# A change to a kernel

A Trainium2 kernel in raw Bass. Each change is traced through the code before it is run; then its result is given, and at the end why.

## The inputs

From the reference program:

~~~python
D_MODEL = 1024
BATCH = 1
SEQ = 512
DEPTH = 2
MIX_WIDTH = D_MODEL
A_WIDTH = MIX_WIDTH // 2
B_WIDTH = MIX_WIDTH - A_WIDTH
A_HEADS = 4
A_V_HEAD = A_WIDTH // A_HEADS
A_QK_HEAD = A_V_HEAD // 2
B_HEAD = 64
B_Q_HEADS = B_WIDTH // B_HEAD
B_KV_HEADS = 2
B_REP = B_Q_HEADS // B_KV_HEADS
GRID_W = 64
ROPE_THETA = 10000.0
NUM_BUCKETS = 32
MAX_DISTANCE = 128
Q_BLOCK = 128
EPS = 1e-6
SPLIT_SIZES = [A_WIDTH, A_WIDTH, A_WIDTH, A_WIDTH,
               B_WIDTH, B_KV_HEADS * B_HEAD, B_KV_HEADS * B_HEAD, B_WIDTH]
IN_COLS = sum(SPLIT_SIZES)
SPLIT_POINTS = [int(v) for v in np.cumsum(SPLIT_SIZES)[:-1]]
N_META = 16
BLOCK = 128
A_HEADS_2 = 8
A_HEAD_DIM = 64
IDX_HEADS = 8
IDX_DIM = 64
TOPK_MAX = 256
N_BUCKETS = 32
B_HEADS = 4
B_QK_DIM = 128
B_V_DIM = 256
ROPE_BASE = 10000.0
C_HEADS = 16
C_HEAD_DIM = 64
D_FF = 2816
CONV_WIDTH = 3
A_Q = A_HEADS_2 * A_HEAD_DIM
A_IQ = IDX_HEADS * IDX_DIM
B_QK = B_HEADS * B_QK_DIM
B_V = B_HEADS * B_V_DIM
EVEN_OUT = A_Q + B_V
def setup_inputs(seed=0):
    out = dict(first_inputs(seed))
    for name, value in second_inputs(seed + 1).items():
        if name != "x":
            out[name + "_2"] = value
    return out
def setup_inputs(seed=0):
    import zlib
    import numpy as np
    out = dict(_drawn_inputs(seed))
    spreads = {}
    factors = {'q_norm_g': 7.156,
     'k_norm_g': 6.982,
     'even_gn_gain_2': 3.692,
     'ffn_conv_b_2': 8.0,
     'rel_bias_2': 3.351}
    for name, (base, spread) in spreads.items():
        noise = np.random.default_rng([zlib.crc32(name.encode()), seed]).standard_normal(out[name].shape)
        drawn = base * np.exp(spread * noise) if base else spread * noise
        out[name] = __import__('jax').numpy.asarray(drawn.astype(out[name].dtype))
    for name, factor in factors.items():
        out[name] = (out[name] * factor).astype(out[name].dtype)
    return out
~~~

## The kernel

This version passes the check below. Parts that the changes do not touch are left out, as marked.

~~~python
import math
from contextlib import ExitStack
import numpy as np
import concourse.bass as bass
from concourse import mybir
F32 = mybir.dt.float32
F32R = mybir.dt.float32r
ACT = mybir.ActivationFunctionType
ALU = mybir.AluOpType
AX = mybir.AxisListType
P = 128
D = 1024
KD = D // P
SEQ = 512
NB1 = SEQ // P
META = 16
TOK = META + SEQ
NB2 = -(-TOK // P)
# ... lines 19 to 22 left out
A_HEADS, A_DV, A_DQK = 4, 128, 64
# ... lines 24 to 32 left out
R_HEADS, R_DK, R_DV = 4, 128, 256
# ... lines 34 to 38 left out
FF_CHUNKS = D_FF // P
FF_HALF = FF_CHUNKS // 2
NEVER = -1e30
OUT_OF_RANKING = -3.0e38
TAKEN = -3.2e38
N_GAINS = 9
COUNT_START = 8
PANEL = 2048
STEP = 16
SLOT = PANEL + KD * STEP
# ... lines 49 to 58 stand in the diff
    def at(self, n):
        return self.base + n
# ... lines 61 to 88 left out
    before = (n[:, None] < n[None, :]).astype(f)
    from_key_on = (n[:, None] >= n[None, :]).astype(f)
    flip = eye[::-1].copy()
    square = np.stack([eye, may_see, (may_see - 1) * f(-OUT_OF_RANKING), (may_see - 1) * f(-8 * NEVER), before,
                       from_key_on, flip], axis=1)
# ... lines 94 to 97 left out
def open_core(nc, ctx, dram):
# ... lines 99 to 101 left out
    def own(name):
        names[name] = names.get(name, -1) + 1
        return f"{name}_{names[name]}" if names[name] else name
    def sb(name, shape, dt=F32, side=None, into=ctx, phase=None):
        size = 4 * math.prod(shape[1:])
        if phase is not None:
            short = (nc.sbuf_top - size - phase if side == "right" else phase - nc.sbuf_base) % PHASE_UNIT
            if short >= ROW_UNIT:
                into.enter_context(nc.sbuf_tensor(own("phase_pad"), [P, short // ROW_UNIT * ROW_UNIT // 4], F32, side=side))
        tile = into.enter_context(nc.sbuf_tensor(own(name), shape, dt, side=side))
        if -(-4 * math.prod(shape[1:]) // ROW_UNIT) % 2:
            into.enter_context(nc.sbuf_tensor(own("row_pad"), [P, ROW_UNIT // 4], F32, side=side))
        return tile
    def ps(name, shape, into=ctx):
        return into.enter_context(nc.psum_tensor(own(name), shape, F32))
    def count(name):
        counter = Count(ctx.enter_context(nc.semaphore(name)))
        c.counters.append(counter)
        return counter
    c.sb, c.ps, c.count = sb, ps, count
    ctx.enter_context(nc.sbuf_tensor("right_pad", [P, ROW_UNIT // 4], F32, side="right"))
    c.hT = sb("hT", [P, KD, TOK])
    c.square = sb("square", [P, 7, P])
# ... lines 125 to 131 stand in the diff
    c.hi = [sb(f"panel_hi{j}", [P, SLOT], F32R, phase=PANEL_PHASE) for j in range(2)]
    c.lo = [sb(f"panel_lo{j}", [P, SLOT], F32R, phase=PANEL_PHASE) for j in range(2)]
    c.landed = [count(f"panel_landed{j}") for j in range(2)]
    c.hi_made, c.lo_made = count("panel_hi_made"), count("panel_lo_made")
# ... lines 136 to 254 left out
    c.panels = Panels(c)
    return c
class Panels:
    def __init__(self, c):
        self.c, self.list, self.landings, self.uses = c, [], [], [0, 0]
    def extend(self, product):
        first = len(self.list)
        for s, seg in enumerate(product.segments):
            for i in range(seg.panels):
                g = len(self.list)
                self.uses[g % 2] += 16 * product.dmas
                before = self.list[-1][3] if self.list else 0
# ... lines 267 to 272 stand in the diff
        product, seg, i, _ = self.list[g]
        if g >= 2:
            sp.wait_ge(self.c.lo_made.sem, COUNT_START + g - 1)
        for out, src in seg.load(raw_view(self.c.raw[g % 2], product), i):
            sp.dma_start(out, src).then_inc(self.c.landed[g % 2].sem, 16)
    def hi(self, act, g):
        if g >= len(self.list):
            return
        c, product = self.c, self.list[g][0]
# ... lines 282 to 305 stand in the diff
    eng.sem_inc(passed.sem, 1)
def stream(c, pe, bank, times, blocks=4):
    for _ in range(times):
        pe.matmul(bank[:, 0:blocks * P], c.eye, c.square[:, 0:blocks, :].rearrange("p a n -> p (a n)"), start=True, stop=True)
class Chain:
    def __init__(self, eng, counter, start=0):
        self.eng, self.counter, self.n = eng, counter, start
    def step(self, ins):
# ... lines 314 to 320 left out
def joining_banks(psum, split):
    if len(split) == 2:
        return (psum[:, 0, 0:split[1] - split[0]],)
# ... lines 324 to 331 stand in the diff
        self.pitch = cols + step
# ... lines 333 to 347 stand in the diff
                done = pe.matmul(banks[b], weight(w, k), a[:, k, u:v], start=(k == 0 and x == 0),
                                 stop=(k == chunks - 1 and x == 2))
    return done
def row_tile(pe, out, at, u, v, w_hi, w_lo, act_hi, act_lo, chunks, before_chunk=None, between=None):
# ... lines 352 to 367 left out
def product_stage(c, product, acts, split, ring, ahead, solo=False):
    nc, panels = c.nc, c.panels
    act_hi, act_lo = acts
    first = product.first
# ... lines 372 to 422 left out
                        if tile[0] == "T":
# ... lines 424 to 429 left out
class Side:
    BANKS = 0
# ... lines 432 to 453 left out
def led_product_stage(c, product, src, tokens, gain, split, update=None, side=None, opened=False, total=None, summed=False, held=None,
                      spread=None):
    nc, panels = c.nc, c.panels
    first = product.first
# ... lines 458 to 461 left out
    own = side.BANKS if side is not None else 0
    width = 2 if wide and tokens > SEQ else 1
    ring = (8 - own) // width
    SUMS, COLUMNS = 6, 7
# ... lines 466 to 479 left out
    with ExitStack() as stage:
# ... lines 481 to 485 left out
        norm = Rstd(c, stage, lambda k: src[:, k, :], tokens, squares=side.room_for_squares() if side is not None else None, total=total, whole=True,
                    spread=wide if spread is None else spread, side=None if held is None else "right", summed=summed, held=held,
                    tree=update.mix if update is not None else None)
        parts = Parts(c, stage if held is None else held, src, tokens, gain, room=whole, side=None if held is None else "right")
# ... lines 490 to 495 left out
        sums, columns = (free[:, 0:tokens], free[:, 1016:1024]) if own else (psum[SUMS][:, 0, :], psum[COLUMNS][:, 0, 504:512])
# ... lines 497 to 521 left out
        with nc.Block() as block:
# ... lines 523 to 609 left out
            def _(pe):
# ... lines 611 to 614 left out
                def tile_at(at):
                    g = next(g for g in range(first, first + n_panels) if at < panels.tiles_before(g + 1) - tile_0)
                    _, seg, _, _ = panels.list[g]
# ... lines 618 to 624 stand in the diff
                            done = pe.matmul(psum[at][:, 0, 0:tokens], tile[1](w, k), a[:, k, 0:tokens], start=begin, stop=end)
# ... lines 626 to 629 left out
                def open_by_chunk():
                    stream(c, pe, psum[SUMS][:, 0], 12, 1)
                    for g in (first, first + 1):
                        pe.wait_ge(c.lo_made.sem, COUNT_START + g + 1)
# ... lines 634 to 652 left out
                    if not wide:
# ... lines 654 to 660 stand in the diff
                if opening:
                    open_by_chunk()
                for g in range(first, first + n_panels):
                    _, seg, i, _ = panels.list[g]
                    w_hi, w_lo = panels.split(pe, g)
# ... lines 666 to 680 left out
                        if tile[0] == "T":
# ... lines 682 to 702 left out
    def __init__(self, c, x, mix):
        self.c, self.x, self.mix = c, x, mix
        self.room = ExitStack()
        self.spread = c.ps("update_spread", [P, SEQ], self.room)
# ... lines 707 to 719 left out
    nc, panels = c.nc, c.panels
    act_hi, act_lo = acts
    mix = update.mix
    first, RING = product.first, 3
# ... lines 724 to 728 left out
        norm = Rstd(c, stage, lambda k: halves(psum[k % RING], SEQ), SEQ, columns=False, spread=update.spread, last_on_pe=True, shape=two)
# ... lines 730 to 764 left out
def load_stage(c, room):
    nc, d = c.nc, c.dram
    with ExitStack() as stage:
# ... lines 768 to 771 left out
        rows = c.sb("line_rows", [P, A2_HEADS], into=stage)
# ... lines 773 to 775 left out
        at = 0
# ... lines 777 to 786 left out
        with nc.Block() as block:
# ... lines 788 to 851 left out
            def _(dve):
                for counter in bumped[1::2]:
                    dve.sem_inc(counter.sem, COUNT_START)
                for b in range(NB1):
                    dve.wait_ge(c.turned.sem, c.turned.at(2 * b + 2))
# ... lines 857 to 863 stand in the diff
                    dve.wait_ge(c.line_made.sem, c.line_made.at(n + 1))
                    dve.tensor_scalar(out, psum_part, 8.0, None, ALU.mult)
            @block.scalar
            def _(act):
                act.dma_start(c.square[:, 0:1, :], d["c_square"][:, 0:1, :]).then_inc(c.eye_landed.sem, 16)
# ... lines 869 to 898 left out
    def __init__(self, c, name, hot_name, heads, table):
        self.c, self.name, self.hot_name, self.heads, self.table = c, name, hot_name, heads, table
        self.stored = c.nc.dram_tensor(f"stored_line_{hot_name}", (heads, table), F32, kind="Internal").ap()
        self.repeated = c.nc.dram_tensor(f"repeated_line_{hot_name}", (P, heads, table), F32, kind="Internal").ap()
        self.parts = [(u, min(u + 512, table)) for u in range(0, table, 512)]
    def room(self, rows, hot, line):
        self.rows, self.hot, self.line = rows, hot, line
# ... lines 906 to 911 left out
    def slide(self, sp, to, width, landed, heads=None):
        u, v = heads or (0, self.heads)
        rows = bass.AP(self.repeated.tensor, P - 1 + u * self.table, [[self.heads * self.table - 1, P], [self.table, v - u], [1, width]])
# ... lines 915 to 923 left out
def turn_stage(c, src, chunks, tiles, rows_of_last, plain=None, parts=None, scale=None, product=None):
    nc = c.nc
    tokens = (tiles - 1) * P + rows_of_last
# ... lines 927 to 980 left out
        rows = [c.sb(f"out_rows{n}", [P, 512], into=stage) for n in range(UNITS)]
        root, rstd = (c.sb(f"out_{what}", [P, NB1], into=stage) for what in ("root", "rstd"))
        sums = c.ps("out_sums", [P, 512], stage)
        psum = [c.ps(f"out_turn{j}", [P, 512], stage) for j in range(RING)]
        order = [(half, b) for half in range(2) for b in range(NB1)]
# ... lines 986 to 1032 left out
    at = lambda t, n: t[:, SEQ * n:SEQ * (n + 1)]
    keys, keys_low, query, query_low = [], [], [], []
    for side in (next_panel % 2, 1 - next_panel % 2):
        hi, lo = c.hi[side], c.lo[side]
# ... lines 1037 to 1046 left out
        rows = HEADS_HALVES[h]
# ... lines 1048 to 1050 left out
    for rows in HEADS_HALVES:
# ... lines 1052 to 1054 left out
    rows = HEADS_HALVES[h % 2]
# ... lines 1056 to 1058 left out
def diff_stage(c, cell, y, sliding, neg_lam, lines, late, parts, norm, spare, heads_turn):
    nc, panels = c.nc, c.panels
# ... lines 1061 to 1065 left out
    U = len(units)
# ... lines 1067 to 1070 left out
    w_hi, w_lo = panel_view(c.hi[a_side], late), panel_view(c.lo[a_side], late)
    with ExitStack() as stage:
        at = lambda t, n: t[:, wide * n:wide * (n + 1)]
# ... lines 1074 to 1077 left out
        neg_max, total, inverse = (c.sb(name, [P, 2 * U], into=stage) for name in ("neg_max", "total", "inverse"))
# ... lines 1079 to 1300 left out
def T_tiles():
    return [("T", lambda w, k, u=u: w[:, k, u:u + P]) for u in (0, P)]
def N_tiles(tiles):
    return [("N", t, 0, 256) for t in range(tiles)]
def copy_out(who, eng, out, psum):
    return eng.activation(out, psum, ACT.Copy) if who == "act" else eng.tensor_copy(out, psum)
def columns(weight, start, cols):
    rows = weight.rearrange("(k p) n -> p k n", p=P)
    def load(out, i):
        return [(out, rows[:, :, bass.ds(start + cols * i, cols)])]
    return load
# ... lines 1312 to 1316 left out
def spread_into(tile_of, tokens):
    def take(eng, p, j, psum, norm):
        return eng.tensor_tensor(two(tile_of(p, j)), halves(psum, tokens), two(norm.spread[:]), ALU.mult)
    return take
def scaled_rows_into(tile, cols=256, start=0, func=ACT.Copy):
    def take(eng, p, j, psum, norm):
        return eng.activation(tile()[:, j, bass.ds(start + cols * p, cols)], psum[:, 0, 0:cols], func, scale=norm.rstd[:, j:j + 1])
# ... lines 1324 to 1338 stand in the diff
ROWS1 = 1792
def repeated(vector, times):
    n = vector.shape[0]
    return bass.AP(vector.tensor, vector.offset, [[0, P], [0, times], [1, n]])
class FirstSide(Side):
    TURNED_ROWS = 3
    HEADS = B_HEADS + B_KV
    def __init__(self, c, stage, layer, cell, room, lam_init, neg_lam, sliding):
        self.c, self.layer, self.cell, self.lam_init, self.neg_lam = c, layer, cell, lam_init, neg_lam
        self.sliding = sliding
        n, half = self.HEADS * B_D, self.HEADS * B_D // 2
        self.qk = cell.rows[:, :, BQ:BQ + n]
        self.squares = [room[:, n * j:n * (j + 1)] for j in range(2)]
        self.parts = [[c.sb(f"rope_part{m}{j}", [P, half], into=stage)[:] for m in range(3)] + [room[:, 2 * n + half * j:2 * n + half * (j + 1)]]
                      for j in range(2)]
        self.gains = c.sb("rope_gains", [P, self.HEADS, B_D], into=stage)
        self.angles = c.sb("rope_angles", [P, NB1, 2, B_D // 2], into=stage)
        self.sums, self.root, self.rstd = (c.sb(f"rope_{what}", [P, NB1, self.HEADS], into=stage) for what in ("sums", "root", "rstd"))
        self.vectors = c.sb("lambda_vectors", [P, 4, A_DQK], into=stage)
        self.product = c.sb("lambda_product", [P, A_DQK], into=stage)
        self.dots, self.powers = (c.sb(f"lambda_{what}", [P, 2], into=stage) for what in ("dots", "powers"))
# ... lines 1360 to 1460 left out
        gain = c.sb("subln_gain", [P, A_HEADS, A_DV], into=stage)
        squares = [c.sb(f"subln_squares{j}", [P, A_HEADS * A_DV], into=stage) for j in range(2)]
        sums, log, rstd = (c.sb(f"subln_{what}", [P, NB1, A_HEADS], into=stage) for what in ("sums", "log", "rstd"))
# ... lines 1464 to 1743 left out
    qk, y, spread = shared[:, 0:8 * SEQ], shared[:, 8 * SEQ:12 * SEQ], shared[:, 12 * SEQ:13 * SEQ]
# ... lines 1745 to 1748 left out
    into, late, out = products
    lam_init = 0.8 - 0.6 * math.exp(-0.3 * layer)
    with ExitStack() as layer_tiles:
        cell.rows = c.sb("rows", [P, NB1, ROWS1], into=layer_tiles)
        cell.qk, y, spread, heads_out = shared_first(shared)
        cell.gate = c.sb("gate_columns", [P, KD // 2, SEQ], into=layer_tiles)
# ... lines 1755 to 1766 left out
            y_parts = [c.sb(f"y_{n}", [P, KD, SEQ], F32R, into=stage, phase=Y_PHASES[layer]) for n in ("hi", "lo")]
# ... lines 1768 to 1799 left out
        first = z[:, 1, Stick.BANK:Stick.BANK + META]
# ... lines 1801 to 2140 left out
def joined_product_stage(c, product, first, rest, parts, split, ahead):
    nc, panels = c.nc, c.panels
# ... lines 2143 to 2147 left out
    (seg,) = product.segments
    with ExitStack() as stage:
# ... lines 2150 to 2153 left out
        with nc.Block() as block:
# ... lines 2155 to 2159 left out
            def _(pe):
# ... lines 2161 to 2166 left out
                def opening_tile(w_hi, w_lo):
                    for n, k in enumerate(ORDER):
                        if k < FIRST:
                            pe.wait_ge(c.head_lo.sem, c.head_lo.at(k + 1))
                        else:
# ... lines 2172 to 2178 stand in the diff
                    return done
                for k in range(TURNS):
                    turn_rest(k)
                for m in range(n_panels):
                    w_hi, w_lo = panels.split(pe, opening + m)
# ... lines 2184 to 2203 left out
            def _(dve):
                panels.lo(dve, opening)
                for k in range(REST):
                    dve.wait_ge(c.act_step.sem, c.act_step.at(k + 1))
                    dve.tensor_tensor(parts[1][:, FIRST + k, :], turn[k % TURNS][:, 0:TOK], parts[0][:, FIRST + k, :].bitcast(F32),
                                      ALU.subtract).then_inc(c.turned_out.sem, 1)
# ... lines 2210 to 2224 left out
class IndexSide(Side):
    BANKS = 2
# ... lines 2227 to 2234 left out
    def __init__(self, c, stage, cell, score, best, spare, first_sliding, total):
        self.first_sliding = first_sliding
        self.c, self.cell, self.score, self.best = c, cell, score, best
        self.query = [c.sb(f"index_query{j}", [P, 512], F32R, side="right", into=stage)[:] for j in range(4)]
        self.keys = c.sb("index_keys", [P, TOK], F32R, side="right", into=stage)[:]
        self.keys_low = [c.sb(f"index_keys_low{j}", [P, TOK], F32R, side="right", into=stage)[:] for j in range(2)]
        self.relu = [*spare, total[:, 0:TOK]]
        self.round = 0
        cell.iw_turned = self.relu[2][64:72, :]
# ... lines 2244 to 2252 left out
        first = self.PER_TILE * (at - self.FIRST_SCORED)
# ... lines 2254 to 2288 left out
        at, x, rows = self.place(b), seen(b), self.query[h % 4][:, (b - 1) * P:b * P]
# ... lines 2290 to 2297 left out
        c, rows = self.c, self.HALVES[h % 2]
# ... lines 2299 to 2342 left out
        before = 2 * n * r
# ... lines 2344 to 2367 left out
        for _ in range(self.ROUNDS_BEFORE.get(at, 0)):
# ... lines 2369 to 2411 left out
RQ, RK, RV, RG = 0, 512, 1024, 2048
class RotarySide(Side):
    def __init__(self, c, rows, shared):
        heads, half = 2 * R_HEADS, R_DK // 2
        self.c, self.rows = c, rows
        y = shared_first(shared)[1]
        self.parts = [y[:, m, :].rearrange("p (h n) -> p h n", h=heads) for m in range(4)]
        self.angles = shared[:, 13 * SEQ:13 * SEQ + NB2 * 2 * half].rearrange("p (b a n) -> p b a n", b=NB2, a=2)
# ... lines 2420 to 2438 left out
def retention_stage(c, rows, y, next_panel):
# ... lines 2440 to 2444 left out
    with ExitStack() as stage:
# ... lines 2446 to 2464 left out
        with nc.Block() as block:
# ... lines 2466 to 2590 left out
            def _(pool):
# ... lines 2592 to 2599 left out
                for i in range(H + 2):
                    for b in BLOCKS2:
                        if i < H:
                            pool.tensor_tensor(gate(i, b), gate(i, b), gain[:, R_DV * i:R_DV * (i + 1)], ALU.mult).then_inc(c.gate_weighted.sem, 1)
# ... lines 2604 to 2612 left out
def add_to_h(c, tiles):
    def take(who, eng, p, j, psum):
        h = two(row_of(c.hT, tiles * p + j))
        return eng.tensor_tensor(h, h, halves(psum, TOK), ALU.add)
# ... lines 2617 to 2625 stand in the diff
            dve.tensor_tensor(two(cell.ik[rows]), index[0:64], spread[0:64], ALU.mult)
        return dve.scalar_tensor_tensor(out=two(cell.iw_turned), in0=index[64:72], scalar=float(np.float32(8 ** -0.5)), in1=spread[64:72],
                                        op0=ALU.mult, op1=ALU.mult)
    def take_values(act, p, j, psum, norm):
        pair = cell.values[:, j, 2 * p:2 * p + 2, :].rearrange("p a (s n) -> p a s n", s=3)
        heads = psum[:, 0, 0:256].rearrange("p (a s n) -> p a s n", a=2, s=2)
        for s in range(2):
# ... lines 2633 to 2643 stand in the diff
    retention, selected, out = products
    split = token_split(False)
    with ExitStack() as layer:
        y = shared[:].rearrange("p (b n) -> p b n", b=NB2)
        norm = ExitStack()
        total = c.sb("even_total", [P, NB2 * P], side="right", into=norm)[:]
# ... lines 2650 to 2653 left out
        with ExitStack() as half:
            cell.qk = c.sb("qk", [P, 8, TOK], into=half)
            with ExitStack() as attention:
# ... lines 2657 to 2661 left out
                with ExitStack() as index:
# ... lines 2663 to 2665 left out
                    led_product_stage(c, selected, c.hT, TOK, 4, split, None, IndexSide(c, index, cell, score, best, spare, first_sliding, total), opened=True,
                                      total=total, summed=True)
                norm.close()
                sliding = c.sb("sliding_bias", [P, A2_HEADS - 1, WIDE2], into=attention)
# ... lines 2670 to 2676 stand in the diff
def odd_products(c):
    w_in, w_out = c.dram["odd_w_in_2"][0], c.dram["odd_w_out_2"][0]
    segments = []
# ... lines 2680 to 2688 stand in the diff
              ((1, P, 400, 512), (0, 0, 32, 912)),
# ... lines 2690 to 2707 left out
class OddTile:
    def __init__(self, n, panel, kind, group, j, half, taken_before):
        self.n, self.panel, self.kind, self.group, self.j, self.half = n, panel, kind, group, j, half
        self.taken_before = taken_before
# ... lines 2712 to 2724 left out
def odd_stage(c, into, q, taken, ahead):
# ... lines 2726 to 2730 left out
    H, GROUP, PER_GROUP = S_HEADS, 4, 13
# ... lines 2732 to 2751 left out
    with ExitStack() as stage:
# ... lines 2753 to 2796 left out
        with nc.Block() as block:
# ... lines 2798 to 2949 left out
            def _(pool):
# ... lines 2951 to 2978 left out
                for h in range(-2, H):
# ... lines 2980 to 2985 left out
                    if new < H:
                        pool.wait_ge(c.plus_hi.sem, c.plus_hi.at(2 * new + 2))
                        after_last(c.plus_lo_pool, new + 1)
                        pool.tensor_tensor(Stick.of(plus_lo[new % 2], 1), Stick.of(soft, 1),
                                           Stick.of(plus_hi[new % 2], 1).bitcast(F32), ALU.subtract).then_inc(c.plus_lo_pool.sem, 1)
            @block.tensor
            def _(pe):
# ... lines 2993 to 2999 left out
                def run(tile):
# ... lines 3001 to 3006 left out
                    w_hi, w_lo = split
                    out = bank_of(tile)
# ... lines 3009 to 3015 stand in the diff
                                done = pe.matmul(out[:, 0:256], a[:, chunk, at:at + P], w[:, chunk, :], start=begin, stop=end,
# ... lines 3017 to 3111 left out
        counter.base += H
    c.y_hi.base += H + 1
# ... lines 3114 to 3120 stand in the diff
    return ahead
def ahead_of_ffn(c, stage, layer):
    raised, *squares = (c.sb(name, [P, TOK], side="right", into=stage)[:] for name in ("raised0", "squares0", "squares1"))
    return Ahead(c, stage, 6 + layer, "right", raised, squares, False)
def ffn_products(c, layer):
    up, gate = (c.dram[n][layer].rearrange("(k p) n -> p k n", p=P) for n in ("ffn_w_up_2", "ffn_w_gate_2"))
    down = c.dram["ffn_w_down_2"][layer].rearrange("(k p) n -> p k n", p=P)
    products = []
    for half in range(2):
# ... lines 3130 to 3132 left out
            return [(out[:, :, 0:P], gate[:, :, at]), (out[:, :, P:2 * P], up[:, :, at])]
# ... lines 3134 to 3145 stand in the diff
            squares, total = [], tree[:, 0, :] if total is None else total
            self.extra_squares = c.sb("extra_squares", [P, KD, self.extra], into=stage) if self.extra else None
        self.c, self.src, self.tokens, self.last_on_pe, self.shape, self.columns = c, src, tokens, last_on_pe, shape, columns
        self.starts = list(range(0, tokens, P)) if whole else block_starts(tokens)
        self.tiles = len(self.starts)
        self.adds = KD - 1 if last_on_pe else KD
        self.staged = tree is not None and spread is not False
# ... lines 3153 to 3159 stand in the diff
        c = self.c
        act.wait_ge(c.sum_added.sem, c.sum_added.at(self.pending + k - 1))
        act.activation(self.shape(self.squares[k % 2]), self.src(k), ACT.Square).then_inc(c.squared.sem, 1)
    def act_extra(self, act):
        if self.extra:
            act.activation(self.extra_squares[:], self.c.hT[:, :, 0:self.extra], ACT.Square).then_inc(self.c.squared.sem, 1)
    def act_tree_square(self, act, k):
        act.activation(self.tree[:, k, :], self.src(k)[:, self.extra:self.tokens], ACT.Square).then_inc(self.c.squared.sem, 1)
# ... lines 3168 to 3181 left out
    def pool_add(self, pool, k):
        c, total = self.c, self.total[:, 0:self.tokens]
        pool.wait_ge(c.squared.sem, c.squared.at(self.pending + k + 1))
        if k == 0:
            pool.tensor_copy(total, self.squares[0]).then_inc(c.sum_added.sem, 1)
        else:
            pool.wait_ge(c.sum_added.sem, c.sum_added.at(self.pending + k))
            pool.tensor_tensor(total, total, self.squares[k % 2], ALU.add).then_inc(c.sum_added.sem, 1)
# ... lines 3190 to 3226 left out
    def close(self):
        c = self.c
        if self.tree is not None:
            squares = ((c.squared, KD + (1 if self.extra else 0)), (c.paired, 6 if self.extra else 3))
        else:
            squares = () if self.summed else ((c.squared, KD), (c.sum_added, self.adds))
        for counter, n in (*squares, (c.sums_ready, self.roots), (c.root_made, self.roots), (c.rstd_ready, self.roots)):
            counter.base += n
# ... lines 3235 to 3242 stand in the diff
                       scale=c.gains[:, self.gain, k:k + 1]).then_inc(c.norm_hi.sem, 1)
    def dve_lo(self, dve, k):
        c = self.c
        dve.wait_ge(c.norm_hi.sem, c.norm_hi.at(self.pending + k + 1))
        dve.scalar_tensor_tensor(out=self.lo[:, k, 0:self.tokens], in0=self.src[:, k, :], scalar=c.gains[:, self.gain, k:k + 1],
                                 in1=self.hi[:, k, 0:self.tokens].bitcast(F32), op0=ALU.mult,
                                 op1=ALU.subtract).then_inc(c.norm_used_dve.sem, 1)
    def wait(self, pe, k):
        pe.wait_ge(self.c.norm_used_dve.sem, self.c.norm_used_dve.at(k + 1))
    def close(self):
        self.c.norm_hi.base += KD
# ... lines 3254 to 3263 stand in the diff
        if 0 <= k < AHEAD:
            self.parts.act_hi(act, k)
            self.norm.act_square(act, k)
    def dve(self, dve, k):
        if 0 <= k < AHEAD:
            self.parts.dve_lo(dve, k)
    def pool(self, pool):
        for k in range(AHEAD):
            self.norm.pool_add(pool, k)
class LastNorm:
    def __init__(self, c, stage):
        self.c = c
        self.squares = [c.sb(f"last_squares{j}", [P, SEQ], into=stage) for j in range(2)]
        self.total = c.sb("last_total", [P, SEQ], into=stage)
    def act_square(self, act, j):
        c = self.c
        act.wait_ge(c.last_added.sem, c.last_added.at(j - 1))
        act.activation(self.squares[j % 2][:], c.hT[:, j, META:TOK], ACT.Square).then_inc(c.last_squared.sem, 1)
    def pool_add(self, pool, j):
        c = self.c
        pool.wait_ge(c.last_squared.sem, c.last_squared.at(j + 1))
        if j == 0:
            pool.tensor_copy(self.total[:], self.squares[0][:]).then_inc(c.last_added.sem, 1)
        else:
            pool.wait_ge(c.last_added.sem, c.last_added.at(j))
            pool.tensor_tensor(self.total[:], self.total[:], self.squares[j % 2][:], ALU.add).then_inc(c.last_added.sem, 1)
# ... lines 3290 to 3295 left out
def ffn_layer(c, layer, products, own, ahead=None, last=None):
    nc, panels = c.nc, c.panels
    first_token = META if last is not None else 0
    before, width = min(first_token, 2), TOK - first_token
# ... lines 3300 to 3307 left out
    def taken(psum, split):
# ... lines 3309 to 3316 left out
    with ExitStack() as stage:
        norm, parts = own.norm, own.parts
# ... lines 3319 to 3326 stand in the diff
        inner = [c.sb(f"inner{j}", [P, width], into=stage) for j in range(2)]
# ... lines 3328 to 3332 left out
        def inner_high(act, n):
            act.wait_ge(c.inner_made.sem, c.inner_made.at(n + 1))
            act.activation(hi[:, n % FF_HALF, :], inner[n % 2][:], ACT.Copy).then_inc(c.inner_hi.sem, 1)
# ... lines 3336 to 3471 left out
def two_blocks(nc, dram):
    with ExitStack() as ctx:
# ... lines 3474 to 3483 left out
        with ExitStack() as blocks:
# ... lines 3485 to 3490 left out
            ffn_stages = [ctx.enter_context(ExitStack()) for _ in range(DEPTH)]
# ... lines 3492 to 3498 stand in the diff
        with ExitStack() as end:
            last = LastNorm(c, end)
            ffn_layer(c, 1, ffn[1], own, last=last)
# ... lines 3502 to 3507 left out
def kernel(**inputs):
# ... lines 3509 to 3514 left out
    for name, a in {**{n: inputs[n] for n in _INS}, **tables()}.items():
        a = _np.ascontiguousarray(a)
        arrays[f"in_{name}_dram"] = a
        dram[name] = nc.dram_tensor(f"in_{name}_dram", a.shape, _mybir.dt.from_np(a.dtype), kind="ExternalInput").ap()
    dram["out"] = nc.dram_tensor("out_dram", (1, SEQ, D), F32, kind="ExternalOutput").ap()
    two_blocks(nc, dram)
    return _run(nc, [arrays], core_ids=[0]).results[0]["out_dram"]
~~~

## The check

Each version is built for the chip and then run in the instruction-level simulator with its race detector on. The run must end, and the outputs must be finite and agree with the reference within bounds. A version can fail by a data race, a semaphore race, a deadlock, NaN or inf, wrong values, a read of memory that it has not written, or a refusal by the build. The simulator fills memory that was never written with NaN and refuses most reads of bytes that still belong to an earlier tile.

## Change 1, to the kernel above

~~~diff
--- before.py
+++ after.py
@@ -49,10 +49,11 @@
 ROW_UNIT = 32
 PHASE_UNIT = 256
 PANEL_PHASE = 0
-SCALED_PHASES = {0: 64, 1: 64, 4: 64, 5: 64, 6: 192, 7: 192}
+SCALED_PHASES = {0: (64, 64), 1: (64, 64), 4: (64, 64), 5: (192, 0), 6: (192, 0), 7: (0, 64)}
 Y_PHASES = (0, 0)
-EVEN_Y_PHASE, QUERY_PHASE = 192, 192
-INNER_PHASES = (192, 0)
+EVEN_Y_PHASES, QUERY_PHASES = (192, 0), (0, 64)
+INNER_PHASES = ((192, 0), (0, 0))
+FLAT_AT, OUT_AT, WIDE_AT, PAIR_AT, VALUES_AT = (0, 0), (16, 16), (16, 16), (32, 32), (16, 0)
 class Count:
     def __init__(self, sem):
         self.sem, self.base = sem, COUNT_START
@@ -125,7 +126,8 @@
     c.eye, c.may_see, c.rank_mask, c.logit_mask, c.before, c.from_key_on, c.flip = (
         c.square[:, i, :] for i in range(7))
     c.ones = sb("ones", [P, P])
-    c.eps = sb("eps", [P, 1])
+    c.small = sb("small", [P, 8])
+    c.eps = c.small[:, 0:1]
     c.gains = sb("gains", [P, N_GAINS, KD])
     c.taps = sb("taps", [P, DEPTH, 4, FF_CHUNKS])
     c.raw = [sb(f"panel_raw{j}", [P, PANEL]) for j in range(2)]
@@ -267,6 +269,9 @@
                 self.landings.append(self.uses[g % 2])
                 self.list.append((product, seg, i, before + len(seg.tiles)))
         return first
+    def views(self, g):
+        c, (product, seg, _, _) = self.c, self.list[g]
+        return tuple(panel_view(t[g % 2], product, at) for t, at in zip((c.hi, c.lo), seg.at))
     def load(self, sp, g):
         if g >= len(self.list):
             return
@@ -282,24 +287,23 @@
         act.wait_ge(c.landed[g % 2].sem, COUNT_START + self.landings[g])
         if g >= 2:
             act.wait_ge(c.product_ready.sem, COUNT_START + self.list[g - 2][3])
-        act.activation(panel_view(c.hi[g % 2], product), raw_view(c.raw[g % 2], product), ACT.Copy).then_inc(c.hi_made.sem, 1)
+        act.activation(self.views(g)[0], raw_view(c.raw[g % 2], product), ACT.Copy).then_inc(c.hi_made.sem, 1)
     def lo(self, dve, g):
         if g >= len(self.list):
             return
         c, product = self.c, self.list[g][0]
         dve.wait_ge(c.hi_made.sem, COUNT_START + g + 1)
-        dve.tensor_tensor(panel_view(c.lo[g % 2], product), raw_view(c.raw[g % 2], product), panel_view(c.hi[g % 2], product).bitcast(F32),
-                          ALU.subtract).then_inc(c.lo_made.sem, 1)
+        hi, lo = self.views(g)
+        dve.tensor_tensor(lo, raw_view(c.raw[g % 2], product), hi.bitcast(F32), ALU.subtract).then_inc(c.lo_made.sem, 1)
     def hi_and_lo(self, dve, g):
         c, product = self.c, self.list[g][0]
         dve.wait_ge(c.landed[g % 2].sem, COUNT_START + self.landings[g])
         dve.wait_ge(c.product_ready.sem, COUNT_START + self.list[g - 2][3])
-        dve.tensor_copy(panel_view(c.hi[g % 2], product), raw_view(c.raw[g % 2], product)).then_inc(c.hi_made.sem, 1)
+        dve.tensor_copy(self.views(g)[0], raw_view(c.raw[g % 2], product)).then_inc(c.hi_made.sem, 1)
         self.lo(dve, g)
     def split(self, pe, g):
-        c, product = self.c, self.list[g][0]
-        pe.wait_ge(c.lo_made.sem, COUNT_START + g + 1)
-        return panel_view(c.hi[g % 2], product), panel_view(c.lo[g % 2], product)
+        pe.wait_ge(self.c.lo_made.sem, COUNT_START + g + 1)
+        return self.views(g)
     def tiles_before(self, g):
         return self.list[g - 1][3] if g else 0
 def hold(eng, passed):
@@ -324,8 +328,8 @@
     u, m, v = split
     return psum[:, 0, 512 - (m - u):512], psum[:, 1, 0:v - m]
 class Segment:
-    def __init__(self, panels, load, tiles, take):
-        self.panels, self.load, self.tiles, self.take = panels, load, tiles, take
+    def __init__(self, panels, load, tiles, take, at=(0, 0)):
+        self.panels, self.load, self.tiles, self.take, self.at = panels, load, tiles, take, at
 class Product:
     def __init__(self, c, chunks, cols, segments, dmas=1, step=0):
         self.chunks, self.cols, self.segments, self.dmas = chunks, cols, segments, dmas
@@ -333,15 +337,16 @@
         self.first = None
 def raw_view(slot_tile, product):
     return slot_tile[:, 0:product.chunks * product.cols].rearrange("p (k n) -> p k n", k=product.chunks)
-def panel_view(slot_tile, product):
-    rows = slot_tile[:, 0:product.chunks * product.pitch].rearrange("p (k n) -> p k n", k=product.chunks)
-    return rows[:, :, 0:product.cols]
+def panel_view(slot_tile, product, at=0):
+    first = max(at + product.cols - product.pitch, 0)
+    rows = slot_tile[:, first:first + product.chunks * product.pitch].rearrange("p (k n) -> p k n", k=product.chunks)
+    return rows[:, :, at - first:at - first + product.cols]
 def wide_tile(pe, out, weight, w_hi, w_lo, act_hi, act_lo, chunks, split, before_chunk=None, between=None):
     banks = out if isinstance(out, tuple) else joining_banks(out, split)
     for k in range(chunks):
         if before_chunk is not None:
             before_chunk(k)
-        for x, (w, a) in enumerate(((w_hi, act_hi), (w_hi, act_lo), (w_lo, act_hi))):
+        for x, (w, a) in enumerate(((w_hi, act_hi), (w_lo, act_hi), (w_hi, act_lo))):
             if between is not None:
                 between(3 * k + x)
             for b, (u, v) in enumerate(zip(split[:-1], split[1:])):
@@ -618,7 +623,7 @@
                     return seg.tiles[at - panels.tiles_before(g) + tile_0], g
                 def chunk(at, k):
                     tile, g = tile_at(at)
-                    w_hi, w_lo = (panel_view(t[g % 2], product) for t in (c.hi, c.lo))
+                    w_hi, w_lo = panels.views(g)
                     for x, (w, a) in enumerate(((w_hi, parts.hi), (w_hi, parts.lo), (w_lo, parts.hi))):
                         begin, end = k == 0 and x == 0, k == KD - 1 and x == 2
                         if tile[0] == "T":
@@ -654,7 +659,7 @@
                         norm.pe_sums(pe, sums, columns)
                 def whole_tile(at):
                     tile, g = tile_at(at)
-                    w_hi, w_lo = (panel_view(t[g % 2], product) for t in (c.hi, c.lo))
+                    w_hi, w_lo = panels.views(g)
                     pe.wait_ge(c.tail_doubled.sem, c.tail_doubled.at(1))
                     tail_tile(pe, psum[at], tile[1] * P, tile[2], tile[3], w_hi, w_lo, parts.hi,
                               product.chunks).then_inc(c.product_ready.sem, 1)
@@ -857,7 +862,7 @@
                     dve.tensor_copy(c.hT[:, 4:8, META + b * P:META + (b + 1) * P],
                                     psum[2 * (b % 2) + 1][:].rearrange("p (k n) -> p k n", k=4)).then_inc(c.turned_out_dve.sem, 1)
                 dve.wait_ge(c.landed[0].sem, COUNT_START + c.panels.landings[0])
-                dve.tensor_copy(c.hi[0][:, 0:PANEL], c.raw[0][:]).then_inc(c.hi_made.sem, 1)
+                dve.tensor_copy(c.panels.views(0)[0], raw_view(c.raw[0], c.panels.list[0][0])).then_inc(c.hi_made.sem, 1)
                 c.panels.lo(dve, 0)
                 for n in parts_by_dve:
                     out, psum_part = scale_part(n)
@@ -1324,15 +1329,15 @@
     return take
 def first_products(c, weight_in, weight_out, cell):
     qk_tile, gate_tile, rows = (lambda p, j: cell.qk[:, 2 * p + j, :]), (lambda p, j: cell.gate[:, 2 * p + j, :]), (lambda: cell.rows)
-    into = Product(c, KD, 256, [Segment(1, columns(weight_in, 0, 256), T_tiles(), spread_into(qk_tile, SEQ)),
-                                Segment(3, columns(weight_in, 2048, 256), N_tiles(NB1), scaled_rows_into(rows, start=BQ)),
-                                Segment(2, columns(weight_in, 256, 256), T_tiles(), spread_into(lambda p, j: qk_tile(p + 1, j), SEQ)),
-                                Segment(2, columns(weight_in, 2816, 256), T_tiles(), spread_into(gate_tile, SEQ)),
-                                Segment(1, columns(weight_in, 1024, 256), N_tiles(NB1), scaled_rows_into(rows, start=AV)),
-                                Segment(2, columns(weight_in, 1536, 256), N_tiles(NB1), scaled_rows_into(rows, start=AG, func=ACT.Silu))])
+    into = Product(c, KD, 256, [Segment(1, columns(weight_in, 0, 256), T_tiles(), spread_into(qk_tile, SEQ), WIDE_AT),
+                                Segment(3, columns(weight_in, 2048, 256), N_tiles(NB1), scaled_rows_into(rows, start=BQ), FLAT_AT),
+                                Segment(2, columns(weight_in, 256, 256), T_tiles(), spread_into(lambda p, j: qk_tile(p + 1, j), SEQ), WIDE_AT),
+                                Segment(2, columns(weight_in, 2816, 256), T_tiles(), spread_into(gate_tile, SEQ), WIDE_AT),
+                                Segment(1, columns(weight_in, 1024, 256), N_tiles(NB1), scaled_rows_into(rows, start=AV), FLAT_AT),
+                                Segment(2, columns(weight_in, 1536, 256), N_tiles(NB1), scaled_rows_into(rows, start=AG, func=ACT.Silu), FLAT_AT)])
     late = Product(c, KD, 256, [Segment(1, columns(weight_in, 768, 256), T_tiles(), None),
                                 Segment(1, columns(weight_in, AV_LATE, 256), N_tiles(NB1), None)])
-    out = Product(c, KD, 256, [Segment(4, columns(weight_out, 0, 256), T_tiles(), None)])
+    out = Product(c, KD, 256, [Segment(4, columns(weight_out, 0, 256), T_tiles(), None, FLAT_AT)])
     return into, late, out
 AV_LATE = 1280
 AV, AG, BQ, BK, BV = 0, 512, 1024, 1536, 1664
@@ -2172,7 +2177,7 @@
                             pe.wait_ge(c.turned_out.sem, c.turned_out.at(k - FIRST + 1))
                             if k - FIRST + TURNS < REST:
                                 turn_rest(k - FIRST + TURNS)
-                        for x, (w, a) in enumerate(((w_hi, parts[0]), (w_hi, parts[1]), (w_lo, parts[0]))):
+                        for x, (w, a) in enumerate(((w_hi, parts[0]), (w_lo, parts[0]), (w_hi, parts[1]))):
                             for b, (u, v) in enumerate(zip(split[:-1], split[1:])):
                                 done = pe.matmul(joining_banks(psum[0], split)[b], seg.tiles[0][1](w, k), a[:, k, u:v],
                                                  start=(n == 0 and x == 0), stop=(n == len(ORDER) - 1 and x == 2))
@@ -2617,9 +2622,9 @@
     return take
 def even_products(c, cell):
     w_in, w_out = c.dram["even_w_in_2"][0], c.dram["even_w_out_2"][0]
-    retention = Product(c, KD, 256, [Segment(8, columns(w_in, 2120, 256), N_tiles(NB2), scaled_rows_into(lambda: cell.rows)),
+    retention = Product(c, KD, 256, [Segment(8, columns(w_in, 2120, 256), N_tiles(NB2), scaled_rows_into(lambda: cell.rows), FLAT_AT),
                                      Segment(4, columns(w_in, 2120 + RG, 256), N_tiles(NB2),
-                                             scaled_rows_into(lambda: cell.rows, start=RG, func=ACT.Silu))])
+                                             scaled_rows_into(lambda: cell.rows, start=RG, func=ACT.Silu), FLAT_AT)])
     def take_index(dve, p, j, psum, norm):
         index, spread = halves(psum, TOK), two(norm.spread[:])
         for rows in (slice(0, 64), slice(64, P)):
@@ -2633,11 +2638,11 @@
             done = act.activation(pair[:, :, 2 * s, :], heads[:, :, s, :], ACT.Copy, scale=norm.rstd[:, j:j + 1])
         return done
     selected = Product(c, KD, 256, [
-        Segment(1, columns(w_in, 1536, 256), T_tiles(), spread_into(lambda p, j: cell.iq[:, j, :], TOK)),
-        Segment(1, columns(w_in, 2048, 256), [("T", lambda w, k: w[:, k, 0:P])], take_index),
-        Segment(1, columns(w_in, 1792, 256), T_tiles(), spread_into(lambda p, j: cell.iq[:, 2 + j, :], TOK)),
-        Segment(4, columns(w_in, 0, 256), T_tiles(), spread_into(lambda p, j: cell.qk[:, 2 * p + j, :], TOK)),
-        Segment(2, columns(w_in, 1024, 256), N_tiles(NB2), take_values)])
+        Segment(1, columns(w_in, 1536, 256), T_tiles(), spread_into(lambda p, j: cell.iq[:, j, :], TOK), PAIR_AT),
+        Segment(1, columns(w_in, 2048, 256), [("T", lambda w, k: w[:, k, 0:P])], take_index, PAIR_AT),
+        Segment(1, columns(w_in, 1792, 256), T_tiles(), spread_into(lambda p, j: cell.iq[:, 2 + j, :], TOK), PAIR_AT),
+        Segment(4, columns(w_in, 0, 256), T_tiles(), spread_into(lambda p, j: cell.qk[:, 2 * p + j, :], TOK), PAIR_AT),
+        Segment(2, columns(w_in, 1024, 256), N_tiles(NB2), take_values, FLAT_AT)])
     out = Product(c, 12, P, [Segment(8, columns(w_out, 0, P), [("T", lambda w, k: w[:, k, :])], add_to_h(c, 1))], step=STEP)
     return retention, selected, out
 def even_layer(c, cell, products, shared, update, ahead_stage):
@@ -2670,7 +2675,7 @@
                 by_columns = c.sb("columns_bias", [P, A2_HEADS, TOK], into=attention)
                 selected_stage(c, cell, score, (first_sliding, sliding), by_columns, cell.values, spare)
             with ExitStack() as stage:
-                parts = [c.sb(f"y_{n}", [P, 12, TOK], F32R, into=stage, phase=EVEN_Y_PHASE) for n in ("hi", "lo")]
+                parts = [c.sb(f"y_{n}", [P, 12, TOK], F32R, into=stage, phase=phase) for n, phase in zip(("hi", "lo"), EVEN_Y_PHASES)]
                 ahead = ahead_of_ffn(c, ahead_stage, 0)
                 joined_product_stage(c, out, cell.qk, y[:, :, 512:1536], parts, split, ahead)
     return ahead
@@ -2680,9 +2685,9 @@
     for group in range(S_HEADS // 4):
         for third in range(3):
             tiles = [("H", j, half) for j in range(2) for half in range(2)] if third < 2 else [("N", u) for u in block_starts(TOK)]
-            segments.append(Segment(1, columns(w_in, 1024 * third + 256 * group, 256), tiles, None))
+            segments.append(Segment(1, columns(w_in, 1024 * third + 256 * group, 256), tiles, None, VALUES_AT if third == 2 else (0, 0)))
     into = Product(c, KD, 256, segments, step=STEP)
-    out = Product(c, KD, 256, [Segment(4, columns(w_out, 0, 256), T_tiles(), add_to_h(c, 2))], step=STEP)
+    out = Product(c, KD, 256, [Segment(4, columns(w_out, 0, 256), T_tiles(), add_to_h(c, 2), OUT_AT)], step=STEP)
     return into, out
 class Stick:
     PIECES = (((0, META, SEQ, 0),),
@@ -3009,7 +3014,8 @@
                     for chunk in range(KD):
                         if tile.n == 0 and chunk >= AHEAD:
                             parts.wait(pe, chunk)
-                        for x, (w, a) in enumerate(((w_hi, parts.hi), (w_hi, parts.lo), (w_lo, parts.hi))):
+                        order = ((w_lo, parts.hi), (w_hi, parts.hi)) if tile.kind == "N" else ((w_hi, parts.hi), (w_lo, parts.hi))
+                        for x, (w, a) in enumerate((*order, (w_hi, parts.lo))):
                             begin, end = chunk == 0 and x == 0, chunk == KD - 1 and x == 2
                             if tile.kind == "N":
                                 at = starts[tile.j]
@@ -3114,7 +3120,7 @@
 def odd_layer(c, products, taken, ahead, ahead_stage):
     into, out = products
     with ExitStack() as layer:
-        q = [c.sb(f"q_{part}", [P, KD, TOK], F32R, into=layer, phase=QUERY_PHASE) for part in ("hi", "lo")]
+        q = [c.sb(f"q_{part}", [P, KD, TOK], F32R, into=layer, phase=phase) for part, phase in zip(("hi", "lo"), QUERY_PHASES)]
         odd_stage(c, into, q, taken, ahead)
         ahead = ahead_of_ffn(c, ahead_stage, 1)
         product_stage(c, out, q, token_split(False), 2, ahead, solo=True)
@@ -3134,12 +3140,13 @@
         def load_down(out, i, first=first):
             return [(out, down[:, first:first + FF_HALF, P * i:P * (i + 1)])]
         products.append(Product(c, KD, 256, [Segment(FF_HALF, load_inner, T_tiles(), None)], dmas=2, step=STEP))
-        products.append(Product(c, FF_HALF, P, [Segment(KD, load_down, [("T", lambda w, k: w[:, k, :])], None)],
+        products.append(Product(c, FF_HALF, P, [Segment(KD, load_down, [("T", lambda w, k: w[:, k, :])], None,
+                                                       FLAT_AT if layer else (0, 0))],
                                 step=0 if layer else STEP))
     return products
 class Rstd:
     def __init__(self, c, stage, src, tokens, squares=None, total=None, whole=False, columns=True, spread=True, last_on_pe=False,
-                 shape=lambda square: square, side=None, summed=False, held=None, tree=None):
+                 shape=lambda square: square, side=None, summed=False, held=None, tree=None, rstd=None):
         self.summed, self.tree = summed, tree
         self.extra = tokens - SEQ if tree is not None else 0
         if tree is not None:
@@ -3153,7 +3160,7 @@
         self.roots = 2 if self.staged else 1
         self.squares = squares if squares is not None else [c.sb(f"squares{j}", [P, tokens], into=stage)[:] for j in range(2)]
         self.total = c.sb("square_total", [P, self.tiles * P if whole else tokens], into=stage)[:] if total is None else total
-        self.rstd = c.sb("rstd", [P, NB2], side=side, into=stage if held is None else held)
+        self.rstd = c.sb("rstd", [P, NB2], side=side, into=stage if held is None else held)[:] if rstd is None else rstd
         self.pending = 0
         self.spread = spread if not isinstance(spread, bool) else c.sb("rstd_spread", [P, tokens], into=stage) if spread else None
     def act_square(self, act, k):
@@ -3235,8 +3242,8 @@
 class Parts:
     def __init__(self, c, stage, src, tokens, gain, room=None, side=None):
         self.c, self.src, self.gain, self.tokens, self.pending = c, src, gain, tokens, 0
-        self.hi, self.lo = (c.sb(f"scaled_{n}", [P, KD, room or tokens], F32R, side, into=stage, phase=SCALED_PHASES.get(gain))
-                            for n in ("hi", "lo"))
+        self.hi, self.lo = (c.sb(f"scaled_{n}", [P, KD, room or tokens], F32R, side, into=stage, phase=phase)
+                            for n, phase in zip(("hi", "lo"), SCALED_PHASES[gain]))
     def act_hi(self, act, k):
         c = self.c
         act.activation(self.hi[:, k, 0:self.tokens], self.src[:, k, :], ACT.Copy,
@@ -3254,10 +3261,10 @@
         self.c.norm_used_dve.base += KD
 AHEAD = KD - 1
 class Ahead:
-    def __init__(self, c, stage, gain, side, total, squares, columns):
+    def __init__(self, c, stage, gain, side, total, squares, columns, rstd=None):
         self.c = c
         self.parts = Parts(c, stage, c.hT, TOK, gain, side=side)
-        self.norm = Rstd(c, stage, lambda k: c.hT[:, k, :], TOK, squares=squares, total=total, columns=columns, spread=None, side=side)
+        self.norm = Rstd(c, stage, lambda k: c.hT[:, k, :], TOK, squares=squares, total=total, columns=columns, spread=None, side=side, rstd=rstd)
     def behind(self, products):
         self.parts.pending = self.norm.pending = KD * products
     def act(self, act, k):
@@ -3319,8 +3326,8 @@
         norm.spread = c.sb("rstd_spread", [P, TOK], into=stage)
         if ahead is not None:
             ahead.behind(1)
-        hi, lo = (c.sb(f"inner_{n}", [P, FF_HALF, width], F32R, into=stage, phase=INNER_PHASES[layer])
-                  for n in ("hi", "lo"))
+        hi, lo = (c.sb(f"inner_{n}", [P, FF_HALF, width], F32R, into=stage, phase=phase)
+                  for n, phase in zip(("hi", "lo"), INNER_PHASES[layer]))
         gated = [c.sb(f"gate{j}", [P, width + 2], into=stage) for j in range(2)]
         conv = [t[:, 0:width] for t in norm.squares]
         raised = [norm.total[:, 0:width], c.sb("raised1", [P, width], into=stage)[:]]
@@ -3492,7 +3499,7 @@
             own = even_layer(c, even_cell, even, shared, update, ffn_stages[0])
         with ExitStack() as layer:
             taken = c.sb("q_taken", [P, TOK], into=layer)
-            ahead = Ahead(c, layer, 5, None, taken[:], own.norm.squares, True)
+            ahead = Ahead(c, layer, 5, None, taken[:], own.norm.squares, True, c.small[:, 1:1 + NB2])
             ffn_layer(c, 0, ffn[0], own, ahead)
             ffn_stages[0].close()
             own = odd_layer(c, odd, taken, ahead, ffn_stages[1])
~~~

### Trace

**Step 1, the hunks in order.**
- Constants: `SCALED_PHASES`, `EVEN_Y_PHASES`, `QUERY_PHASES`, `INNER_PHASES` become (hi, lo) pairs. Five `*_AT` offset pairs are added.
- `c.eps` becomes column 0 of `c.small` [P, 8].
- `Panels.views(g)` is new; `hi`, `lo`, `hi_and_lo`, `split` use it on `c.hi`/`c.lo`. `Segment` gains `at`; `panel_view` gains `at`.
- `wide_tile`, `opening_tile` and the odd `run` reorder three matmuls in a PSUM group.
- `chunk` and `whole_tile` read `panels.views(g)`; `load_stage` writes panel 0 through it.
- The products name offsets; y, q, scaled and inner tiles get a phase per part.
- `Rstd`/`Ahead` take `rstd`; the gain 5 Ahead gets `c.small[:, 1:1 + NB2]`.

**Step 2, does every offset view stay in its slot?** SLOT = 2048 + 8*16 = 2176 elements.
- Step 0, 8 chunks of 256, pitch 256: `first = max(at, 0)`. At 0 the view is 0:2048, at 16 it is 16:2064, at 32 it is 32:2080. The slice inside each row is `at - first` = 0 to 256. Inside 2176.
- Step 16, pitch 272, at 16: `first = max(16+256-272, 0) = 0`; rows 0:2176, columns 16:272. Exactly the slot. At 0, `max(-16, 0) = 0`, as before.
- Twelve chunks of 128, step 16: 12*144 = 1728. Eleven chunks: 11*128 = 1408 or 11*144 = 1584. All fit.
The starts are 64 or 128 bytes in, so 4-byte alignment holds.

**Step 3, do writer and reader of a panel name the same bytes?** The first panel, g=0, is `into` with WIDE_AT. `load_stage` writes `c.panels.views(0)[0]`, hi[0] 16:2064; `lo(dve, 0)` reads that hi view and writes lo[0] 16:2064; `split(pe, 0)` returns the same views. The list is filled by then, as the same code reads `landings[0]`. The out shape [P, 8, 256] matches `raw_view`. A middle panel with VALUES_AT has hi at 16 and lo at 0: `views` zips (c.hi, c.lo) with (16, 0), and all users unpack in that order. The explicit `panel_view(c.hi[a_side], late)` in `diff_stage` uses at=0, and both `late` segments keep the default (0, 0). These agree.

**Step 4, can a shifted panel overwrite its predecessor early?** Panel g=2 has FLAT 0:2048 over g=0's 16:2064 in slot 0. `hi` waits `product_ready` at `COUNT_START + self.list[g - 2][3]`, here the last tile of panel 0, and `lo` waits `hi_made` at g+1, which follows it. The wait covers the whole slot whatever the offset. The raw tile is not shifted, and `load` still waits `lo_made`. No wait value or increment changed.

**Step 5, do attention stages keep scratch in the moved bytes?** The printed scratch is `at(t, n)` = SEQ*n, four times 512, 0:2048 of hi and lo. The first `out` panel in each of the first layers is FLAT, still 0:2048. After `retention_stage`, the next panel is PAIR_AT, 32:2080. Elements 2048:2080 are new there; the stage's use of slots is left out, and so are the lines that make `spare`. This remains the least visible overlap. No printed line puts scratch above 2048.

**Step 6, the matmul order.** In `wide_tile`, `start=(k == 0 and x == 0)` and `stop` at x == 2 keep their positions, so the opener is still the first matmul in each bank and clears the bits there. The three products are the same set {hi·hi, lo·hi, hi·lo}. `before_chunk(k)` runs before all three, so no operand is read earlier than the wait. In `opening_tile` the waits also stand before the x loop. In the odd `run`, kind "N" opens with `(w_lo, parts.hi)`; `split` has waited `lo_made`, which implies both weight parts. `parts.wait` is ahead of the loop. `*order` is a pair, giving three entries, so x reaches 2. Only fp32 rounding order moves. Whether `order` is also read in the hidden part of `run` cannot be seen.

**Step 7, `c.small`.** The old eps took 4 bytes, one 32-byte unit, plus a row pad. The new tile is 32 bytes, one unit, plus the same pad: no growth. `1:1 + NB2` with NB2 = ceil(528/128) = 5 is 1:6, within 8 and clear of column 0, which is eps. Does somebody write the rstd columns before they are read? They are written by the same `Rstd` that owned the tile before, under `self.rstd`; only gain 5 receives them, so two norms never share. `self.rstd` is now an AP; uses such as `norm.rstd[:, j:j + 1]` slice an AP equally well. An eps read beside an rstd write touches different bytes.

**Step 8, does `SCALED_PHASES[gain]` raise where `.get` did not?** Keys are 0, 1, 4, 5, 6, 7. Printed gains are 4, 5 and 6 + layer = 6, 7; the first layers' call is left out, while entries 0 and 1 stand for two layers. No printed call passes another gain.

**Step 9, space, FFN layer 0.** Left fixed tiles: 16896+3584+512+64+320+704+16384+34816 = 73280. Right: 3*2112 + 2*16896 + 96 = 40224. Then q_taken 2112, scaled 33792, spread 2112, inner 46464, gates 2*2176 = 4352, raised1 2112, inner pair 4224. The sum is 208672 of about 212992; lines 3328 to 3332 are hidden.
Pad growth with q_taken ending at 64 mod 256: old left pads and rstd come to 0+64+0+64 = 128; new are 128+64+128+128 = 448, so +320. On the right, gain 6's lo moves from 192 to 0: +192. Together +512 bytes against about 4.2 KiB visible. One more hidden 2112-byte tile still fits; two would already have filled the passing version.

**Step 10, space in the odd layer.** Old: 0, rstd 64, then 64 to reach 192, total 128. New: 128, 64, 0, 64, total 256. Growth is 128 bytes; the full sum cannot be formed. Moving rstd out removes 64 bytes and the pad that they would cause. In the even layer y is 25344 = 99*256, so (192, 0) adds 64, and the right side adds 192 for gain 6.

**Step 11, weighing.** No printed line yields an unordered access, a wrong view or a bad count. The riskiest new access is the panel bytes 2048:2080 under PAIR_AT, ordered against earlier panels by the `product_ready` wait on `list[g - 2][3]`. The remaining doubts are space in hidden stages and scratch above 2048. The forecast is that the version should pass.

Verdict before the run: it passes the check (chance of passing: 86 in 100).

### Result

The version passed the check. It also gave the right result on a Trainium2 chip.

## Why change 1 passed

A near version read memory that it had not written, or went out of bounds:

~~~text
RuntimeError: Attempt to read data for sbuf tensor panel_hi0 (id: 18) accessed memory that's partially uninitialized
~~~

From that version to this one:

~~~diff
--- before.py
+++ after.py
@@ -863,5 +863,5 @@
                                     psum[2 * (b % 2) + 1][:].rearrange("p (k n) -> p k n", k=4)).then_inc(c.turned_out_dve.sem, 1)
                 dve.wait_ge(c.landed[0].sem, COUNT_START + c.panels.landings[0])
-                dve.tensor_copy(c.hi[0][:, 0:PANEL], c.raw[0][:]).then_inc(c.hi_made.sem, 1)
+                dve.tensor_copy(c.panels.views(0)[0], raw_view(c.raw[0], c.panels.list[0][0])).then_inc(c.hi_made.sem, 1)
                 c.panels.lo(dve, 0)
                 for n in parts_by_dve:
~~~

The place most easily broken is the first panel, which `load_stage` splits outside `Panels.hi`. Panel 0 belongs to `into`, whose first segment has `WIDE_AT`, (16, 16). With step 0 the pitch is 256, so `panel_view` gives `first = 16` and elements 16:2064 of the slot. This version writes `c.panels.views(0)[0]` from `raw_view(c.raw[0], c.panels.list[0][0])`, both of shape [P, 8, 256]. `lo` and `split` then use the same `self.views(g)`, so writer and readers name the same 2048 elements.

The near version kept `dve.tensor_copy(c.hi[0][:, 0:PANEL], c.raw[0][:])`, which fills 0:2048, while `lo(dve, 0)` reads 16:2064. Elements 2048:2064, the last 16 of chunk 7, were never written. The message names `panel_hi0` as "partially uninitialized"; the likely reader is that first subtract, since the message names no instruction. The rows would also have been 16 columns out of place (not run that far).

The rule that the subtract's read of `panel_hi0` must touch only written memory comes from the stated check and the message; the extents come from the code. Reuse of slot 0 at another offset by panel 2 stays ordered because `hi` waits for `product_ready` at `self.list[g - 2][3]`, which covers every tile of panel 0.

The trace in hindsight. Step 3 decided it: it matched the writer in `load_stage` with both readers at 16:2064.

Step 5 is false in "The printed scratch is `at(t, n)` = SEQ*n": `diff_stage` also prints `wide * n`, whose bounds are left out, and the count of four is not printed either. Step 9's fixed left sum of 73280 omits the phase pad before the panels, 192 bytes if the base is a multiple of 256. Its right sum of 40224 likewise omits the pad before gain 6's hi, 96 bytes if the top is a multiple of 256 and only the tiles it counts lie there. Step 10's "Growth is 128 bytes" counts the left side only; on the right, gain 7's lo at phase 64 after hi at 0 needs a pad of 192, while hi's move from 192 to 0 takes 64 off its own pad.

Steps 5, 9 and 10 rested on left-out lines; the passing run settles their doubts on space and scratch for this version.

To carry over. When a shared view gains an offset, check every place that writes or reads the buffer by a raw slice, the special path for the first panel above all, and compare the element ranges on both sides.
